# A change to a kernel

A Trainium2 kernel in Tile. Each change is traced through the code before it is run; then its result is given, and at the end why.

## The inputs

From the reference program:

~~~python
D_MODEL = 1024
BATCH = 1
SEQ = 512
DEPTH = 1
HEAD_DIM = 64
BLOCK = 128
EPS = 1e-6
NEG_INF = -1e30
SWA_Q_HEADS = 8
SWA_KV_HEADS = 2
SWA_WINDOW = 128
DIL_PATTERNS = ((128, 1), (512, 4), (2048, 16))
N_DIL = 3
DIL_HEADS = 4
SSM_GROUP = 16
SSM_GROUPS = 32
SSM_WIDTH = SSM_GROUP * SSM_GROUPS
SSM_STATE = 64
DT_MIN = 1e-3
DT_MAX = 1e-1
N_BRANCH = 3
FFN_DIM = 2816
CONV_WIDTH = 3
A_Q = SWA_Q_HEADS * HEAD_DIM
A_KV = SWA_KV_HEADS * HEAD_DIM
B_Q = N_DIL * DIL_HEADS * HEAD_DIM
B_KV = DIL_HEADS * HEAD_DIM
GATE_W = N_BRANCH * D_MODEL
IN_SPLITS = (A_Q, A_KV, A_KV, B_Q, B_KV, B_KV, SSM_WIDTH, GATE_W)
IN_WIDTH = A_Q + 2 * A_KV + B_Q + 2 * B_KV + SSM_WIDTH + GATE_W
kernel_name = "hybrid_swa_dilated_s5_gated_block"
~~~

The reference program's inputs, by name, type and shape:

~~~text
x: float32 [1, 512, 1024]
norm_mix: float32 [1, 1024]
w_in: float32 [1, 1024, 5632]
attn_sinks: float32 [1, 8]
ssm_lambda_re: float32 [1, 32, 64]
ssm_lambda_im: float32 [1, 32, 64]
ssm_log_dt: float32 [1, 32]
ssm_b_re: float32 [1, 32, 64, 16]
ssm_b_im: float32 [1, 32, 64, 16]
ssm_c_re: float32 [1, 32, 16, 64]
ssm_c_im: float32 [1, 32, 16, 64]
ssm_d: float32 [1, 512]
w_glu: float32 [1, 512, 512]
b_glu: float32 [1, 512]
w_branch_a: float32 [1, 512, 1024]
w_branch_b: float32 [1, 256, 1024]
w_branch_c: float32 [1, 512, 1024]
w_out: float32 [1, 1024, 1024]
norm_ffn: float32 [1, 1024]
w_up: float32 [1, 1024, 5632]
conv_w: float32 [1, 3, 5632]
conv_b: float32 [1, 5632]
w_down: float32 [1, 2816, 1024]
norm_final: float32 [1024]
~~~

## The kernel

This version passes the check below. Parts that the changes do not touch are left out, as marked.

~~~python
import math
from contextlib import ExitStack
import concourse.bass as bass
import concourse.tile as tile
from concourse import mybir
from concourse._compat import with_exitstack
from concourse.masks import make_identity
F32 = mybir.dt.float32
F32R = mybir.dt.float32r
I32 = mybir.dt.int32
AF = mybir.ActivationFunctionType
ALU = mybir.AluOpType
AX = mybir.AxisListType
T = 512
DM = 1024
KD = DM // 128
NT = T // 128
FF = 2816
NF = FF // 128
EPS = 1e-6
NEG = -1e30
SCALE = 0.125
C_QA, C_KA, C_VA, C_QD, C_KD, C_VD, C_U, C_G = 0, 512, 640, 768, 1536, 1792, 2048, 2560
# ... lines 24 to 30 left out
):
    nc = tc.nc
    V, S, G, PE, SY = nc.vector, nc.scalar, nc.gpsimd, nc.tensor, nc.sync
    ctx.enter_context(tc.manual_schedule())
    const = ctx.enter_context(tc.tile_pool(name="const", bufs=1))
    st = ctx.enter_context(tc.tile_pool(name="st", bufs=4))
    hp_ = ctx.enter_context(tc.tile_pool(name="hT", bufs=1))
    yp = ctx.enter_context(tc.tile_pool(name="y8k", bufs=3))
    sl = ctx.enter_context(tc.tile_pool(name="sl", bufs=46))
    dr = ctx.enter_context(tc.tile_pool(name="dr", bufs=2, space=bass.MemoryType.DRAM))
    psp = ctx.enter_context(tc.tile_pool(name="psp", bufs=2, space=bass.MemoryType.PSUM))
    PSB = {"mm": 2, "sc": 2, "pt": 2, "o": 2}
    def slot(shape, dt=F32, name="s"):
        return sl.tile(shape, dt, tag="s", name=name)
    def y8(shape, dt=F32, name="y"):
        return yp.tile(shape, dt, tag="y8", name=name)
    def bank(tag, shape=(128, 512), name=None):
        return psp.tile(list(shape), F32, tag=tag, bufs=PSB[tag], name=name or tag)
    def cst(shape, name, dt=F32):
        return const.tile(shape, dt, name=name)
    def copy_act(o, i, scale=None):
        if scale is None:
            S.activation(o, i, AF.Copy)
        else:
            S.activation(o, i, AF.Copy, scale=scale)
    class Chunk:
        def __init__(self, loads, pieces):
            self.loads, self.defs, self.p = loads, pieces, {}
            self.own = pieces[0][2] is not None
        def load(self):
            self.raw = st.tile([128, 2048], F32, tag="raw", bufs=2, name="raw")
            for dst, src in self.loads:
                SY.dma_start(dst(self.raw), src)
        def split(self, i, hi_eng=None, lo_eng=None):
            shape, pairs, mk = self.defs[i]
            hi, lo = (mk or piece)(shape, "whi"), (mk or piece)(shape, "wlo")
            for view, src in pairs:
                r = src(self.raw)
                if hi_eng is None:
                    copy_act(view(hi), r)
                else:
                    hi_eng.tensor_copy(view(hi), r)
                (lo_eng or V).tensor_tensor(view(lo), r, view(hi).bitcast(F32), op=ALU.subtract)
            self.p[i] = (hi, lo)
    def piece(shape, tag):
        return st.tile(shape, F32R, tag=tag, name=tag)
    def full(t):
        return t
    def cols(w, c0):
        def v(r):
            return r[:, :].rearrange("p (k n) -> p k n", n=256)
        c = Chunk([(v, w.rearrange("(k p) n -> p k n", p=128)[:, :, c0:c0 + 256])],
                  [([128, 4, 256], [(lambda t: t[:, :, :], lambda r, i=i: v(r)[:, 4 * i:4 * i + 4, :])], None)
                   for i in range(2)])
        c.get = lambda k, a: tuple(t[:, k % 4, a * 128:a * 128 + 128] for t in c.p[k // 4])
        return c
    def qcols(w, cc):
        def v(r):
            return r[:, :].rearrange("p (k g n) -> p k g n", g=2, n=128)
        def src(r, i, j):
            return v(r)[:, 4 * i:4 * i + 4].rearrange("p k g (j d) -> p k j g d", j=2)[:, :, j, :, :]
# ... lines 92 to 103 left out
        def v(r):
            return r[:, :].rearrange("p (k n) -> p k n", n=n)
# ... lines 106 to 108 left out
        def get(k, a):
            o = a * 128 % pc
            return tuple(t[:, k, o:o + 128] for t in c.p[a * 128 // pc])
# ... lines 112 to 114 left out
        def v(r):
            return r[:, 0:nk * 512].rearrange("p (k n) -> p k n", n=512)
# ... lines 117 to 124 left out
    def mm3(ps, w, xh, xl, first, last):
        wh, wl = w
        PE.matmul(ps, wh, xh, start=first, stop=False)
        PE.matmul(ps, wh, xl, start=False, stop=False)
        PE.matmul(ps, wl, xh, start=False, stop=last)
    def mm3m(ps, xh, xl, w, first, last):
        wh, wl = w
        PE.matmul(ps, xh, wh, start=first, stop=False)
        PE.matmul(ps, xh, wl, start=False, stop=False)
        PE.matmul(ps, xl, wh, start=False, stop=last)
    def tile_mm(ps, w, c, nk, act, o=slice(0, T)):
        for k in range(nk):
            xh, xl = act(k)
            mm3(ps[:, o], w.get(k, c), xh[:, o], xl[:, o], k == 0, k == nk - 1)
    units = []
    plan = {}
    def add(chunk, fn):
        units.append((chunk, fn))
        return len(units) - 1
    def before(u, *fns):
        plan.setdefault(u, []).extend(fns)
    def run(first, live):
        order, last, count = [], {}, {}
        for u, (c, _) in enumerate(units):
            if id(c) not in last:
                order.append(c)
            last[id(c)] = u
            count[id(c)] = count.get(id(c), 0) + 1
        state = {"loaded": 1, "live": live}
        done = [0] * len(order)
        done[0] = len(first.defs)
        def load_to(n):
            while state["loaded"] < min(n, len(order)):
                order[state["loaded"]].load()
                state["loaded"] += 1
        def split_to(ci, n):
            if ci >= len(order):
                return
            c = order[ci]
            while done[ci] < min(n, len(c.defs)):
                if not c.own:
                    if state["live"] == 4:
# ... lines 167 to 169 left out
                done[ci] += 1
            if done[ci] == len(c.defs):
                load_to(ci + 3)
        load_to(3)
        cur, used = -1, {}
        for u, (c, fn) in enumerate(units):
            ci = order.index(c)
            cur = max(cur, ci)
            split_to(ci, 99)
            assert done[ci] == len(c.defs)
            k = used[ci] = used.get(ci, 0) + 1
            if cur + 1 < len(order):
                split_to(cur + 1, -(-len(order[cur + 1].defs) * k // count[id(c)]))
            for f in plan.get(u, []):
                f()
            fn()
            if last[id(c)] == u and not c.own:
                state["live"] -= 4 if c is first else len(c.defs)
    mhalf = cst([128, 1], "mhalf")
    V.memset(mhalf, -0.5)
    warm = cst([128, 1], "warm")
    S.activation(warm, mhalf, AF.Tanh)
    ident = cst([128, 128], "ident")
    make_identity(nc, ident)
    xa = [y8([128, 2, DM], name=f"x{i}") for i in range(2)]
    def load_x(t):
        SY.dma_start(xa[t // 2][:, t % 2, :], x[0, t * 128:(t + 1) * 128, :])
    load_x(0)
    load_x(1)
    vrow = cst([20, 128], "vrow")
    SY.dma_start(vrow[0:8, :], norm_mix.rearrange("o (k p) -> (o k) p", p=128))
    SY.dma_start(vrow[8:16, :], norm_ffn.rearrange("o (k p) -> (o k) p", p=128))
    SY.dma_start(vrow[16:20, :], b_glu.rearrange("o (k p) -> (o k) p", p=128))
    cu = [cols(w_in[0], C_U + c * 256) for c in range(2)]
    cu[0].load()
    load_x(2)
    load_x(3)
    prow = cst([80, 128], "prow")
    V.memset(prow, 0.0)
    lrow = cst([80, 34], "lrow")
    SY.dma_start(prow[0:16, :], lam_re.rearrange("o (q g) p -> (o q) (g p)", g=2))
    SY.dma_start(prow[16:32, :], lam_im.rearrange("o (q g) p -> (o q) (g p)", g=2))
    SY.dma_start(lrow[32:48, 32:34], log_dt.rearrange("o (q g) -> (o q) g", g=2))
    SY.dma_start(lrow[64:80, 0:32], d_skip.rearrange("o (q c) -> (o q) c", c=32))
    cu[1].load()
    braw = [slot([128, 16, 16], name="braw") for _ in range(2)]
    for tl, src in zip(braw, (b_re, b_im)):
        SY.dma_start(tl, src.rearrange("o (q g) p h -> (o g p) q h", g=2))
    craw = [slot([128, 4, 2, 64], name="craw") for _ in range(2)]
    for tl, src in zip(craw, (c_re, c_im)):
        for d in range(2):
            SY.dma_start(tl[:, :, d, :], src.rearrange("o (a b) h p -> (o b h) a p", b=8))
    sink = cst([128, 8], "sink")
    SY.dma_start(sink, attn_sinks.to_broadcast([128, 8]))
    hT = [hp_.tile([128, KD, T], F32R, tag=n, name=n) for n in ("hTh", "hTl")]
    stat = cst([128, 32], "stat")
    def rstd_of(dst, ss):
        V.tensor_scalar(dst, ss, 1.0 / DM, EPS, op0=ALU.mult, op1=ALU.add)
        G.tensor_tensor(dst, dst, mhalf.to_broadcast(list(dst.shape)), op=ALU.pow)
    def to_hT(pair, xs, gcol, dst, tags, hook=lambda kk: None):
        for kk in range(KD // 2):
            pb = bank(tags[kk % len(tags)], (128, 2, 256), name="nt")
            for a in range(2):
                for t in range(2):
                    k = 2 * kk + a
                    PE.transpose(pb[:, a, t * 128:(t + 1) * 128], xs[t](k), ident)
            for a in range(2):
                k = 2 * kk + a
                o = slice(pair * 256, pair * 256 + 256)
                S.activation(dst[0][:, k, o], pb[:, a, :], AF.Copy, scale=gcol[:, k:k + 1])
                V.scalar_tensor_tensor(dst[1][:, k, o], pb[:, a, :], gcol[:, k:k + 1],
                                       dst[0][:, k, o].bitcast(F32), op0=ALU.mult, op1=ALU.subtract)
            hook(kk)
    vcol = cst([128, 20], "vcol")
    bglu_h = cst([128, 4], "bglu_h")
    def square1(t):
        junk = st.tile([128, DM], F32, tag="whi", name="junk")
        S.activation(junk, xa[t // 2][:, t % 2, :], AF.Square, accum_out=stat[:, t:t + 1])
    def scale1(t):
        xv = xa[t // 2][:, t % 2, :]
        rstd_of(stat[:, 4 + t:5 + t], stat[:, t:t + 1])
        V.tensor_scalar(xv, xv, stat[:, 4 + t:5 + t], None, op0=ALU.mult)
    def trans1(pair):
        to_hT(pair, [lambda k, i=i: xa[pair][:, i, k * 128:(k + 1) * 128] for i in range(2)], vcol[:, 0:8], hT,
              ("pt", "sc", "pt", "sc"))
    def h_act(k):
        return hT[0][:, k, :], hT[1][:, k, :]
    P0_, P1_ = slice(0, 256), slice(256, 512)
    uT = [None]
    ups = {}
    def u_first(c):
        for a in range(2):
            ups[c, a] = bank("mm" if c == 0 else "o")
            for wl in range(2):
                for k in range(KD):
                    w, (xh, xl) = cu[c].get(k, a), h_act(k)
                    if wl:
                        PE.matmul(ups[c, a][:, P0_], w[1], xh[:, P0_], start=False, stop=k == KD - 1)
                    else:
                        PE.matmul(ups[c, a][:, P0_], w[0], xh[:, P0_], start=k == 0, stop=False)
                        PE.matmul(ups[c, a][:, P0_], w[0], xl[:, P0_], start=False, stop=False)
    def u_second(c):
        if c == 0:
            uT[0] = y8([128, 4, T], name="uT")
        for a in range(2):
            tile_mm(ups[c, a], cu[c], a, KD, h_act, P1_)
            copy_act(uT[0][:, 2 * c + a, :], ups[c, a])
    maskA = cst([128, 256], "maskA")
    maskB = cst([128, 256], "maskB")
    mask2 = cst([128, 128], "mask2")
    nsink = cst([128, 8], "nsink")
    i32 = cst([128, 32], "i32")
    mod4 = cst([128, 4], "mod4")
    def masks_pool():
        G.memset(maskA, 0.0)
        G.memset(maskB, 0.0)
        for m_, strict in ((maskA, 1), (maskB, 0)):
            G.affine_select(out=m_[:, 128:256], in_=m_[:, 128:256], pattern=[[-1, 128]], base=0,
                            channel_multiplier=1, compare_op=ALU.is_ge, fill=NEG)
            G.affine_select(out=m_[:, 0:128], in_=m_[:, 0:128], pattern=[[1, 128]], base=-strict,
                            channel_multiplier=-1, compare_op=ALU.is_ge, fill=NEG)
    def masks_dve():
        V.tensor_reduce(mod4, ident[:, :].rearrange("p (a b) -> p b a", b=4), axis=AX.X, op=ALU.add)
        V.tensor_scalar(mod4, mod4, -1.0, -NEG, op0=ALU.add, op1=ALU.mult)
        V.tensor_tensor(mask2[:, :].rearrange("p (a b) -> p a b", b=4),
                        maskB[:, 128:256].rearrange("p (a b) -> p a b", b=4),
                        mod4[:, None, :].to_broadcast([128, 32, 4]), op=ALU.min)
        V.tensor_scalar(nsink, sink, -1.0, None, op0=ALU.mult)
        V.tensor_reduce(i32, ident[:, :].rearrange("p (b c) -> p c b", c=32), axis=AX.X, op=ALU.add)
    cnt = [0]
    def tiny(n=16, dt=F32):
        cnt[0] += 1
        return cst([128, n], f"t{cnt[0]}", dt)[:, :]
    def ts(o, i, s1, op0, s2=None, op1=None):
        if op1 is None:
            V.tensor_scalar(o, i, s1, None, op0=op0)
        else:
            V.tensor_scalar(o, i, s1, s2, op0=op0, op1=op1)
        return o
    def stt(o, a, s, b, op0, op1):
        V.scalar_tensor_tensor(o, a, s, b, op0=op0, op1=op1)
        return o
    def tt(o, a, b, op, eng=None):
        (eng or V).tensor_tensor(o, a, b, op=op)
        return o
    MUL, ADD, SUB = ALU.mult, ALU.add, ALU.subtract
    MAGIC = 12582912.0
    def exact_exp(o, i):
        c = ts(tiny(), i, -87.0, ALU.max, 88.0, ALU.min)
        k = ts(tiny(), c, 1.0 / math.log(2.0), MUL, MAGIC, ADD)
        ts(k, k, MAGIC, SUB)
        r = stt(tiny(), k, -0.693359375, c, MUL, ADD)
        stt(r, k, 2.12194440e-4, r, MUL, ADD)
        p = ts(tiny(), r, 1.0 / 5040.0, MUL)
        for f in (720.0, 120.0, 24.0, 6.0, 2.0, 1.0):
            stt(p, p, 1.0 / f, r, ADD, MUL)
        e = tiny(dt=I32)
        ts(e, k, 127.0, ADD, 8388608.0, MUL)
        return stt(o, p, 1.0, e.bitcast(F32), ADD, MUL)
    def exact_sincos(sn, cs, th):
        k = ts(tiny(), th, 2.0 / math.pi, MUL, MAGIC, ADD)
        ts(k, k, MAGIC, SUB)
        r = stt(tiny(), k, -1.5703125, th, MUL, ADD)
        stt(r, k, -4.837512969970703125e-4, r, MUL, ADD)
        stt(r, k, -7.549789948768648e-8, r, MUL, ADD)
        r2 = tt(tiny(), r, r, MUL)
        s = ts(tiny(), r2, -1.9515295891e-4, MUL)
        stt(s, s, 8.3321608736e-3, r2, ADD, MUL)
        stt(s, s, -1.6666654611e-1, r2, ADD, MUL)
        stt(s, s, 1.0, r, ADD, MUL)
        c = ts(tiny(), r2, 2.443315711809948e-5, MUL)
        stt(c, c, -1.388731625493765e-3, r2, ADD, MUL)
        stt(c, c, 4.166664568298827e-2, r2, ADD, MUL)
        stt(c, c, -0.5, r2, ADD, MUL)
        ts(c, c, 1.0, ADD)
        f = ts(tiny(), k, 0.25, MUL, -0.375, ADD)
        ts(f, f, MAGIC, ADD)
        ts(f, f, MAGIC, SUB)
        q = stt(tiny(), f, -4.0, k, MUL, ADD)
        e1, e2, e3 = (ts(tiny(), q, float(v), ALU.is_equal) for v in (1, 2, 3))
        odd = tt(tiny(), e1, e3, ADD)
        even = ts(tiny(), odd, -1.0, MUL, 1.0, ADD)
        sg = tt(tiny(), e2, e3, ADD)
        ts(sg, sg, -2.0, MUL, 1.0, ADD)
        cg = tt(tiny(), e1, e2, ADD)
        ts(cg, cg, -2.0, MUL, 1.0, ADD)
        a, b = tt(tiny(), s, even, MUL), tt(tiny(), c, odd, MUL)
        tt(a, a, b, ADD)
        tt(sn, a, sg, MUL)
        a, b = tt(tiny(), c, even, MUL), tt(tiny(), s, odd, MUL)
        tt(a, a, b, ADD)
        tt(cs, a, cg, MUL)
    def cmul(o, a, b, t, eng=None):
        tt(t[0], a[0], b[0], MUL, eng)
        tt(t[1], a[1], b[1], MUL, eng)
        tt(t[2], a[0], b[1], MUL, eng)
        tt(t[3], a[1], b[0], MUL, eng)
        tt(o[0], t[0], t[1], SUB, eng)
        tt(o[1], t[2], t[3], ADD, eng)
    pcol = cst([128, 80], "pcol")
    lr, li, ld, dcol = pcol[:, 0:16], pcol[:, 16:32], pcol[:, 32:48], pcol[:, 64:80]
    dt_, mag, sn, cs, ar, ai, fr, fi, mag4 = (tiny() for _ in range(9))
    W, Vw, V0, V0b, DI, eb, ea = [], [], [], [], [], [], []
    def bc(v):
        return v[:, :, None].to_broadcast([128, 16, 16])
    def ssm_exp():
        V.tensor_copy(prow[32:48, :].rearrange("q (g p) -> q g p", g=2),
                      lrow[32:48, 32:34, None].to_broadcast([16, 2, 64]))
        V.tensor_copy(prow[64:80, :].rearrange("q (b c) -> q b c", b=4),
                      lrow[64:80, None, 0:32].to_broadcast([16, 4, 32]))
        pp = bank("pt")
        PE.transpose(pp[:, 0:80], prow, ident[0:80, 0:80])
        V.tensor_copy(pcol, pp[:, 0:80])
        exact_exp(dt_, ld)
        exact_exp(mag, tt(tiny(), lr, dt_, MUL))
    def ssm_trig():
        exact_sincos(sn, cs, tt(tiny(), li, dt_, MUL))
        tt(ar, mag, cs, MUL)
        tt(ai, mag, sn, MUL)
        ct = [tiny() for _ in range(4)]
        def csq(a):
            o = (tiny(), tiny())
            cmul(o, a, a, ct, G)
            return o
        pw = [csq(csq((cs, sn)))]
        for _ in range(6):
            pw.append(csq(pw[-1]))
        te, ta = slot([128, 2, 16, 16], name="eb"), slot([128, 2, 16, 8], name="ea")
        tc_ = slot([128, 4, 16, 8], name="esc")
        eb.extend(te[:, i] for i in range(2))
        ea.extend(ta[:, i] for i in range(2))
        for tab, lv, p0 in ((eb, 4, 0), (ea, 3, 4)):
            G.memset(tab[0][:, :, 0:1], 1.0)
            G.memset(tab[1][:, :, 0:1], 0.0)
            for l in range(lv):
                n = 1 << l
                p = [v[:, :, None].to_broadcast([128, 16, n]) for v in pw[p0 + l]]
                cmul([tab[i][:, :, n:2 * n] for i in range(2)], [tab[i][:, :, 0:n] for i in range(2)], p,
                     [tc_[:, i, :, 0:n] for i in range(4)], G)
    wt = []
    def ssm_b():
        nr = ts(tiny(), ar, -1.0, ADD)
        den = tt(tiny(), lr, lr, MUL)
        tmp = tt(tiny(), li, li, MUL)
        tt(den, den, tmp, ADD)
        V.reciprocal(den, den)
        tt(fr, nr, lr, MUL)
        tt(fi, ai, lr, MUL)
        tt(tmp, ai, li, MUL)
        tt(fr, fr, tmp, ADD)
        tt(fr, fr, den, MUL)
        tmp2 = tt(tiny(), nr, li, MUL)
        tt(fi, fi, tmp2, SUB)
        tt(fi, fi, den, MUL)
        tt(mag4, mag, mag, MUL)
        tt(mag4, mag4, mag4, MUL)
        W.append(y8([128, 2, 4, 16, 16], name="W"))
        wt.extend(slot([128, 2, 16, 16], name="wt") for _ in range(2))
        cmul([W[0][:, i, 3] for i in range(2)], [b[:, :, :] for b in braw], [bc(fr), bc(fi)],
             [t[:, i] for t in wt for i in range(2)])
    def ssm_bpow(tau):
        cmul([W[0][:, i, tau] for i in range(2)], [W[0][:, i, tau + 1] for i in range(2)], [bc(ar), bc(ai)],
             [t[:, i] for t in wt for i in range(2)])
    def ssm_c():
        v0 = slot([128, 2, 16, 16], name="V0")
        for i in range(2):
            pb = bank("pt")
            for a in range(4):
                PE.transpose(pb[:, a * 128:(a + 1) * 128], craw[i][:, a].rearrange("r d p -> r (d p)"), ident)
            pbv = pb[:, :].rearrange("p (q g h) -> p q g h", g=2, h=16)
            for g in range(2):
                copy_act(v0[64 * g:64 * g + 64, i], pbv[64 * g:64 * g + 64, :, g, :])
        V0.extend(v0[:, i] for i in range(2))
        DI.append(slot([128, 16, 32], name="DI"))
        tt(DI[0], i32[:, None, :].to_broadcast([128, 16, 32]), dcol[:, :, None].to_broadcast([128, 16, 32]), MUL)
        for i in range(2):
            V0b.append(slot([128, 16, 2, 16], name="V0b"))
            G.memset(V0b[i], 0.0)
            for g in range(2):
                p = slice(64 * g, 64 * g + 64)
                copy_act(V0b[i][p, :, g, :], V0[i][p], scale=None if i == 0 else -1.0)
    def ssm_cpow():
        Vw.append(y8([128, 2, 4, 16, 16], name="Vw"))
        vt = [slot([128, 2, 16, 16], name="vt") for _ in range(2)]
        prev = V0
        for k in range(4):
            nxt = [Vw[0][:, i, k] for i in range(2)]
            cmul(nxt, prev, [bc(ar), bc(ai)], [t[:, i] for t in vt for i in range(2)], G)
            prev = nxt
    BD, INJ, OB, TZ, US = {}, {}, {}, {}, {}
    def expand(dst, src, j, scale=None):
        G.memset(dst, 0.0)
        for g in range(2):
            p = slice(64 * g, 64 * g + 64)
            copy_act(dst[p, :, :, g, :], src[p].rearrange("p k (t j) h -> p t k j h", j=4)[:, :, :, j, :], scale=scale)
    def ssm_bd(j):
        BD[j] = [slot([128, 4, 4, 2, 16], name="bd") for _ in range(2)]
        for i in range(2):
            expand(BD[j][i], W[0][:, i], j)
        US[j] = slot([128, 4, 128], name="us")
        for tau in range(4):
            V.tensor_copy(US[j][32 * tau:32 * tau + 32],
                          uT[0][32 * j:32 * j + 32].rearrange("p t (c a) -> p t c a", a=4)[:, :, :, tau])
    def ssm_inj(j):
        bd = BD.pop(j)
        INJ[j] = [slot([128, 4, 128], name="inj") for _ in range(2)]
        for i in range(2):
            pb = bank("pt")
            for t in range(4):
                PE.transpose(pb[:, t * 128:(t + 1) * 128],
                             bd[i][:, t].rearrange("p k g h -> p (k g h)"), ident)
            copy_act(INJ[j][i][:, :, :], pb[:, :].rearrange("p (t c) -> p t c", t=4))
        pk = bank("o", (128, 4, 32))
        for t in range(4):
            for i in range(2):
                PE.matmul(pk[:, t, :], bd[i][:, t].rearrange("p k g h -> p (k g h)"),
                          V0b[i][:, 4 * t + j].rearrange("p g h -> p (g h)"), start=(i == 0), stop=(i == 1))
        tz = TZ[j] = slot([128, 4, 4, 32], name="tz")
        G.memset(tz, 0.0)
        for ti in range(4):
            for to in range(ti, 4):
                b = 3 - (to - ti)
                o = tz[32 * ti:32 * ti + 32, :, to, :]
                if to == ti:
                    tt(o, pk[96:128, :, :], DI[0][96:128].rearrange("p (t j) c -> p t j c", j=4)[:, :, j, :], ADD)
                else:
                    copy_act(o, pk[32 * b:32 * b + 32, :, :])
    def ssm_ob(j):
        OB[j] = [slot([128, 4, 4, 2, 16], name="ob") for _ in range(2)]
        for i in range(2):
            expand(OB[j][i], Vw[0][:, i], j, None if i == 0 else -1.0)
    yS = []
    Es, Xs, A4s = {}, {}, {}
    def ssm_e(j):
        def v(tab):
            return tab.rearrange("p (t j) b -> p t j b", j=4)[:, :, j, :]
        b = [v(t)[:, :, None, :].to_broadcast([128, 4, 8, 16]) for t in eb]
        a = [v(t)[:, :, :, None].to_broadcast([128, 4, 8, 16]) for t in ea]
        E = [slot([128, 4, 8, 16], name="E") for _ in range(2)]
        t0 = slot([128, 4, 8, 16], name="et")
        tt(E[0], b[0], a[0], MUL, G)
        tt(t0, b[1], a[1], MUL, G)
        tt(E[0], E[0], t0, SUB, G)
        tt(E[1], b[0], a[1], MUL, G)
        tt(t0, b[1], a[0], MUL, G)
        tt(E[1], E[1], t0, ADD, G)
        Es[j] = [e[:, :, :, :].rearrange("p t a b -> p (t a b)") for e in E]
        A4s[j] = slot([128, 4, 128], name="a4")
        V.tensor_copy(A4s[j], mag4.rearrange("p (t j) -> p t j", j=4)[:, :, j:j + 1].to_broadcast([128, 4, 128]))
        V.memset(A4s[j][:, :, 0:1], 0.0)
    def ssm_m1(j):
# ... lines 521 to 536 left out
        V.tensor_tensor_scan(a, a4, zr, 0.0, op0=MUL, op1=ADD)
        V.tensor_tensor_scan(b, a4, zi, 0.0, op0=MUL, op1=ADD)
        X = [slot([128, 4, 128], name="X") for _ in range(2)]
        x3 = slot([128, 512], name="xt")[:, :]
        def sh(v):
            return v.rearrange("p (t c) -> p t c", c=128)[:, :, 0:127]
# ... lines 543 to 551 left out
    def ssm_m2(j):
# ... lines 553 to 555 left out
        py = bank("o", (128, 4, 128))
# ... lines 557 to 561 left out
        for tau in range(4):
# ... lines 563 to 565 left out
            else:
                copy_act(o, py[32 * tau:32 * tau + 32])
    def to_nat(src, name, strided=False):
        pb = bank("pt")
        v = src[:, :].rearrange("p (i r) -> p r i", r=4) if strided else src[:, :].rearrange("p (b i) -> p b i", b=4)
# ... lines 571 to 576 left out
    def proj_unit(chunk, a, key):
        def fn():
            ps = bank("mm")
            tile_mm(ps, chunk, a, KD, h_act)
            proj[key] = slot([128, T], name="pj")
            copy_act(proj[key], ps)
        return add(chunk, fn)
    ya = []
    VA = []
    def attn_a(i):
        nk = 1 if i == 0 else 2
        k0 = 0 if i == 0 else (i - 1) * 128
        mx, nm, l, es = (cst([128, 8], f"{n}{i}") for n in ("mxA", "nmA", "lA", "esA"))
        kA = proj["kA"]
        P = {}
        for jp in range(2):
            pb = [bank("sc", (128, 2, 256)) for _ in range(2)]
            for a in range(2):
                for g in range(2):
                    p = slice(64 * g, 64 * g + 64)
                    PE.matmul(pb[g][:, a, 0:nk * 128], proj["qA", 2 * jp + a][p, i * 128:i * 128 + 128],
                              kA[p, k0:k0 + nk * 128], start=True, stop=True)
            for g in range(2):
                sm = slot([128, 2, 256], name="smA")
                for a in range(2):
                    h = g * 4 + 2 * jp + a
                    P[h] = sm[:, a, 0:nk * 128]
                    V.tensor_tensor_reduce(out=P[h], in0=pb[g][:, a, 0:nk * 128],
                                           in1=maskA[:, 256 - nk * 128:256], scale=1.0, scalar=-3e38,
                                           op0=ADD, op1=ALU.max, accum_out=mx[:, h:h + 1])
            if jp == 0:
                yield
        stt(nm, mx, -SCALE, nsink, MUL, ALU.min)
        tt(es, sink, nm, ADD)
        S.activation(es, es, AF.Exp)
        for h in range(8):
            S.activation(P[h], P[h], AF.Exp, bias=nm[:, h:h + 1], scale=SCALE, accum_out=l[:, h:h + 1])
        tt(l, l, es, ADD)
        V.reciprocal(l, l)
        for h in range(8):
            ts(P[h], P[h], l[:, h:h + 1], MUL)
        yield
        if not ya:
            ya.extend(y8([128, 4, T], F32R, name=f"ya{n}") for n in range(2))
        po = bank("o")
        for kb in range(nk):
            pTs = []
            for g in range(2):
                pb = bank("pt")
                for j in range(4):
                    PE.transpose(pb[:, j * 128:(j + 1) * 128], P[g * 4 + j][:, kb * 128:(kb + 1) * 128], ident)
                pT = slot([128, T], name="pTA")
                copy_act(pT, pb)
                pTs.append(pT)
            yield
            for g in range(2):
                PE.matmul(po[64 * g:64 * g + 64, :], VA[0][:, k0 // 128 + kb, 64 * g:64 * g + 64], pTs[g],
                          start=(kb == 0), stop=(kb == nk - 1), skip_group_check=True)
        pov = po[:, :].rearrange("p (j q) -> p j q", j=4)
        o = slice(i * 128, i * 128 + 128)
        copy_act(ya[0][:, :, o], pov)
        tt(ya[1][:, :, o], pov, ya[0][:, :, o].bitcast(F32), SUB)
        yield
    zh, zl, yc = {}, {}, []
    GC = math.sqrt(2.0 / math.pi)
# ... lines 642 to 651 left out
    def glu_unit(chunk, t):
        def fn():
            if not yc:
                yc.extend(y8([128, 4, T], F32R, name=f"yc{i}") for i in range(2))
            ps = bank("mm")
            tile_mm(ps, chunk, t, 4, lambda k: (zh[k], zl[k]))
            a = slot([128, T], name="gl")
            S.activation(a, ps, AF.Tanh, bias=bglu_h[:, t:t + 1], scale=0.25)
            stt(a, a, 1.0, yS[0][:, t, :], ADD, MUL)
            copy_act(yc[0][:, t, :], a, scale=0.25)
            stt(yc[1][:, t, :], a, 0.25, yc[0][:, t, :].bitcast(F32), MUL, SUB)
        return add(chunk, fn)
    yb = {}
    VB = {}
    def r4(v):
        return v.rearrange("p (i r) -> p r i", r=4)
    def attn_b(hp):
# ... lines 669 to 700 left out
        d1 = dr.tile([T, 4], F32, tag="d1", name="d1")
        nlp = cst([128, 4, 2, 2], f"nlpB{hp}")
        SQ = G
# ... lines 704 to 745 left out
        d2 = dr.tile([T, 2], F32, tag="d2", name="d2")
# ... lines 747 to 796 left out
    m, th = {}, {}
    def gate_unit(chunk, a, b, d):
        def fn():
            ps = bank("mm")
            tile_mm(ps, chunk, a, KD, h_act)
            t = slot([128, T], name="th")
            S.activation(t, ps, AF.Tanh, scale=0.5)
            if b == 0:
                m[d] = t
            else:
                th[b, d] = t
        return add(chunk, fn)
    def gate_chunks(b):
        return [cols(w_in[0], C_G + b * DM + c * 256) for c in range(4)]
    mh, ml = {}, {}
    def branch_unit(chunk, a, nk, act, b, d):
        def fn():
            ps = bank("mm")
            tile_mm(ps, chunk, a, nk, act)
            if b == 0:
                stt(m[d], m[d], 1.0, ps, ADD, MUL)
                return
            t = th.pop((b, d))
            stt(t, t, 1.0, ps, ADD, MUL)
            tt(m[d], m[d], t, ADD, G if b == 1 else V)
            if b == 2:
                mh[d], ml[d] = slot([128, T], F32R, name="mh"), slot([128, T], F32R, name="ml")
                copy_act(mh[d], m[d], scale=0.5)
                stt(ml[d], m[d], 0.5, mh[d][:, :].bitcast(F32), MUL, SUB)
        return add(chunk, fn)
    def branch_units(nk, loads, act, b):
        n = 2048 // nk
        us_ = []
        for c in range(DM // n):
            ch = rows(nk, n, loads(c * n, n))
            for a in range(n // 128):
                us_.append(branch_unit(ch, a, nk, act, b, c * (n // 128) + a))
        return us_
    x1 = []
    acc = {}
    ssq, fss = cst([128, 16], "ssq"), cst([128, 16], "fss")
    xs = {}
    h2 = []
    def h2_act(k):
        return h2[0][:, k, :], h2[1][:, k, :]
    def residual(t, half, ps, sq):
        o = slice(half * 512, half * 512 + 512)
        v = x1[t // 2][:, t % 2, o]
        tt(v, v, ps, ADD)
        S.activation(ps, v, AF.Square, accum_out=sq[:, half * 4 + t:half * 4 + t + 1])
    def rms(t, sq):
# ... lines 848 to 850 left out
        return r
    def out_unit(chunk, pair, half, ci, last):
        def fn():
            if not x1:
                x1.extend(y8([128, 2, DM], name=f"x1{i}") for i in range(2))
                for t in range(NT):
                    SY.dma_start(x1[t // 2][:, t % 2, :], x[0, t * 128:(t + 1) * 128, :])
            toks = (2 * pair, 2 * pair + 1)
            first = ci == (0 if half == 0 else 0)
            order = [(t, k) for k in range(4) for t in toks]
            if first:
                for t in toks:
                    acc[t] = bank(("sc", "o") [half] if pair == 0 else ("sc", "mm")[half], name="acc")
            if ci == 1:
                order = [(t, k) for t in toks for k in range(4)]
            for t, k in order:
                kk = ci * 4 + k
                o = slice(t * 128, t * 128 + 128)
                mm3m(acc[t], mh[kk][:, o], ml[kk][:, o], chunk.get(k), kk == 0, kk == KD - 1)
                if kk == KD - 1:
                    residual(t, half, acc[t], ssq)
                    if last:
                        r = rms(t, ssq)
                        xs[t] = [slot([128, 512], name="xs") for _ in range(2)]
                        for hf in range(2):
                            ts(xs[t][hf], x1[t // 2][:, t % 2, hf * 512:hf * 512 + 512], r, MUL)
        return fn
    def norm2(pair):
        if not h2:
            h2.extend(hp_.tile([128, KD, T], F32R, tag=n, name=n + "2") for n in ("hTh", "hTl"))
        to_hT(pair, [lambda k, x_=xs[2 * pair + i]: x_[k // 4][:, k % 4 * 128:k % 4 * 128 + 128] for i in range(2)],
              vcol[:, 8:16], h2, ("pt", "pt"))
    cpar = cst([128, 4, NF * 2], "cpar")
    cws = []
    def conv_load():
        for i in range(2):
            cws.append(slot([88, 128], name="cw"))
            for a in range(2):
                k = 2 * i + a
                src = conv_w[0, k] if k < 3 else conv_b[0]
                SY.dma_start(cws[i][44 * a:44 * a + 44, :], src.rearrange("(k p) -> k p", p=128))
    def conv_params():
        for i in range(2):
            pb = bank("pt")
            PE.transpose(pb[:, 0:88], cws[i], ident[0:88, 0:88])
            V.tensor_copy(cpar[:, 2 * i:2 * i + 2, :].rearrange("p a k -> p (a k)"), pb[:, 0:88])
    def conv(dst, ps, f):
        S.activation(dst, ps, AF.Identity, bias=cpar[:, 3, f:f + 1], scale=cpar[:, 2, f:f + 1])
        stt(dst[:, 1:T], ps[:, 0:T - 1], cpar[:, 1, f:f + 1], dst[:, 1:T], MUL, ADD)
        stt(dst[:, 2:T], ps[:, 0:T - 2], cpar[:, 0, f:f + 1], dst[:, 2:T], MUL, ADD)
    gh, gl, cc = {}, {}, {}
    fps = {}
    def up_use(c, a, val):
        ps = fps.pop((c, a, val))
        if c not in cc:
            cc[c] = y8([128, 4, T], name="cc")
# ... lines 907 to 916 left out
        copy_act(gh[f], v)
        tt(gl[f], v, gh[f][:, :].bitcast(F32), SUB)
    def up_unit(chunk, c, a, val, o, tag):
        def fn():
            if o.start == 0:
                fps[c, a, val] = bank(tag, name="up")
            tile_mm(fps[c, a, val], chunk, a, KD, h2_act, o)
            if o.stop == T:
                up_use(c, a, val)
        return fn
    gfin = []
    def load_gfin():
        gfin.append(hp_.tile([128, DM], F32, tag="hTh", name="gfin"))
        SY.dma_start(gfin[0], norm_final[None, :].to_broadcast([128, DM]))
    DTAG = (("mm", "mm", "o", "o"), ("sc", "sc", "pt", "pt"))
    def down_unit(chunk, half, k0, n):
        def fn():
            if k0 == 0:
                for t in range(NT):
                    acc[t] = bank(DTAG[half][t], name="acc")
            order = [(t, k) for k in range(n) for t in range(NT)]
            if k0 + n == NF:
                order = [(t, k) for t in range(NT) for k in range(n)]
            for t, k in order:
                o = slice(t * 128, t * 128 + 128)
                kk = k0 + k
                mm3m(acc[t], gh[kk][:, o], gl[kk][:, o], chunk.get(k), kk == 0, kk == NF - 1)
                if kk == NF - 1:
                    residual(t, half, acc[t], fss)
                    if half == 1:
                        r = rms(t, fss)
                        row = x1[t // 2][:, t % 2, :]
                        for hf in range(2):
                            o = slice(hf * 512, hf * 512 + 512)
                            stt(row[:, o], row[:, o], r, gfin[0][:, o], MUL, MUL)
                            SY.dma_start(out[0, t * 128:(t + 1) * 128, o], row[:, o])
        return fn
    masks_pool()
    wup = bank("o", name="wup")
    for i in range(44):
        PE.transpose(wup[:, 0:128], ident, ident)
    square1(0)
    scale1(0)
    square1(1)
    scale1(1)
    pv = bank("o")
    PE.transpose(pv[:, 0:20], vrow, ident[0:20, 0:20])
    V.tensor_copy(vcol, pv[:, 0:20])
    V.tensor_scalar(bglu_h, vcol[:, 16:20], 0.5, None, op0=ALU.mult)
    cu[0].split(0, None, G)
    trans1(0)
    cu[0].split(1, V, V)
    square1(2)
    square1(3)
    u_first(0)
    scale1(2)
    scale1(3)
    cu[1].split(0, V, G)
    cu[1].split(1, V, G)
    trans1(1)
    masks_dve()
    u_first(1)
    u_second(0)
    add(cu[1], lambda: u_second(1))
    for c in range(2):
        ch = qcols(w_in[0], c)
        for a in range(2):
            proj_unit(ch, a, ("qA", 2 * c + a))
    ch = cols(w_in[0], C_KA)
# ... lines 986 to 995 left out
    def loads_a(c0, n):
        v = w_branch_a[0].rearrange("(g j d) n -> g d j n", g=2, j=4)
        return [(lambda r, g=g: r[64 * g:64 * g + 64, :, :], v[g][:, :, c0:c0 + n]) for g in range(2)]
# ... lines 999 to 1015 left out
    branch_units(4, lambda c0, n: [(lambda r: r, wc[:, :, c0:c0 + n])],
                 lambda k: (yc[0][:, k, :], yc[1][:, k, :]), 2)
    u_out = len(units)
    mk = lambda shape, tag: slot(shape, F32R, name="wo")
    ko = [krows(w_out[0], 4 * (i % 2), 4, 512 * (i // 2), mk if i < 2 else None) for i in range(4)]
    for pair, half, last in ((0, 0, False), (0, 1, True), (1, 1, False), (1, 0, True)):
        for ci in range(2):
            add(ko[2 * half + ci], out_unit(ko[2 * half + ci], pair, half, ci, last))
    u_up = len(units)
    for c in range(NF // 2):
        cg, cv = cols(w_up[0], c * 256), cols(w_up[0], FF + c * 256)
        for o in ((P0_, P1_) if c == 0 else (slice(0, T),)):
            for val, ch in enumerate((cg, cv)):
                for a in range(2):
                    add(ch, up_unit(ch, c, a, val, o, ("mm", "o")[val]))
    u_down = len(units)
    for half in range(2):
        k0 = 0
        for n in (2, 4, 4, 4, 4, 4):
            ch = krows(w_down[0], k0, n, half * 512)
            add(ch, down_unit(ch, half, k0, n))
            k0 += n
    def st_(g):
        return lambda: next(g)
    A = [attn_a(i) for i in range(4)]
    B = [attn_b(i) for i in range(2)]
    before(0, ssm_exp)
    before(0, ssm_trig)
    before(0, ssm_b, ssm_c)
    before(1, lambda: ssm_bpow(2), ssm_cpow)
    before(2, lambda: ssm_bpow(1), lambda: ssm_bpow(0))
    before(3, lambda: ssm_bd(0))
    before(4, lambda: ssm_inj(0), lambda: ssm_bd(1), lambda: ssm_e(0))
    before(5, lambda: ssm_inj(1), lambda: ssm_bd(2), lambda: ssm_ob(0))
    before(6, lambda: ssm_inj(2), lambda: ssm_bd(3), lambda: ssm_m1(0), lambda: ssm_e(1))
    before(7, lambda: ssm_inj(3), st_(A[0]), lambda: ssm_ob(1))
    before(8, lambda: VA.append(to_nat(proj["vA"], "VA")), st_(A[0]), lambda: ssm_ob(2), lambda: ssm_ob(3))
    before(9, lambda: ssm_m2(0), lambda: ssm_m1(1), lambda: ssm_e(2))
    before(10, st_(A[0]), st_(A[1]))
    before(11, st_(A[0]), st_(A[1]))
# ... lines 1056 to 1064 left out
    before(21, st_(A[3]), lambda: gelu(1), lambda: VB.setdefault(0, [to_nat(proj["vB", 0], "VB0")]))
    before(22, lambda: gelu(2), lambda: VB[0].append(to_nat(proj["vB", 0], "VB1", True)))
    before(23, lambda: gelu(3), lambda: VB.setdefault(1, [to_nat(proj["vB", 1], "VB0")]))
    before(24, lambda: VB[1].append(to_nat(proj["vB", 1], "VB1", True)))
    for u, h in ((25, 0), (27, 0), (29, 0), (31, 0), (33, 1), (35, 1), (36, 0), (37, 1), (38, 1), (39, 0), (40, 0),
                 (41, 0), (41, 1), (42, 0), (43, 1), (44, 1), (45, 1), (46, 1)):
# ... lines 1071 to 1077 left out
_INS = ['x', 'norm_mix', 'w_in', 'attn_sinks', 'ssm_lambda_re', 'ssm_lambda_im', 'ssm_log_dt', 'ssm_b_re',
        'ssm_b_im', 'ssm_c_re', 'ssm_c_im', 'ssm_d', 'w_glu', 'b_glu', 'w_branch_a', 'w_branch_b', 'w_branch_c',
        'w_out', 'norm_ffn', 'w_up', 'conv_w', 'conv_b', 'w_down', 'norm_final']
_OUTS = [((1, 512, 1024), 'float32')]
def kernel(**inputs):
# ... lines 1083 to 1086 left out
    from concourse.bass_utils import run_bass_kernel_spmd as _run
    nc = _bacc.Bacc("TRN2", target_bir_lowering=False, num_devices=1)
    arrays, args = {}, []
    for name in _INS:
        a = _np.ascontiguousarray(inputs[name])
        arrays[f"in_{name}_dram"] = a
        args.append(nc.dram_tensor(f"in_{name}_dram", a.shape, _mybir.dt.from_np(a.dtype), kind="ExternalInput").ap())
    for i, (shape, dtype) in enumerate(_OUTS):
        dt = _mybir.dt.from_np(_np.dtype(dtype))
        args.append(nc.dram_tensor(f"out_{i}_dram", shape, dt, kind="ExternalOutput").ap())
    with _tile.TileContext(nc) as tc:
# ... lines 1098 to 1101 left out
~~~

## The check

Each version is built for the chip and then run in the instruction-level simulator with its race detector on. The run must end, and the outputs must be finite and agree with the reference within bounds. A version can fail by a data race, a semaphore race, a deadlock, NaN or inf, wrong values, a read of memory that it has not written, or a refusal by the build. The simulator fills memory that was never written with NaN and refuses most reads of bytes that still belong to an earlier tile. Tile gives a tile its slot at its first write; tiles of one tag take their slots in the order in which the code first writes them, while other ready work may be reordered; a deadlock over slots is found when the kernel is built. The race detector takes semaphore waits and drains, with what follows from them, as order. Queue order serves between TensorE's matmuls and transposes, except in the row-tile case below; on another engine it does not order a compute instruction's write after an earlier compute instruction's read, whatever the distance. It also counts as data races, when nothing orders them, two engines on one PSUM bank and 32-partition quadrant, reads included; two matmuls from different row tiles of one tiling mode into one bank and quadrant; and two Pool instructions in which different Q7 cores both read or both write the same 16 partitions, the cores being counted from each operand's start partition. A wait on an engine's compute instruction covers its earlier compute instructions. Most reads of SBUF or PSUM bytes last written under another tensor's name are refused, padding included.

## Change 1, to the kernel above

~~~diff
--- before.py
+++ after.py
@@ -185,6 +185,28 @@
             fn()
             if last[id(c)] == u and not c.own:
                 state["live"] -= 4 if c is first else len(c.defs)
+    queue = []
+    deferring = [False]
+    def emit(fn):
+        if deferring[0]:
+            queue.append(fn)
+        else:
+            fn()
+    def pump(n):
+        for _ in range(min(n, len(queue))):
+            queue.pop(0)()
+    def ts(o, i, s1, op0, s2=None, op1=None):
+        if op1 is None:
+            emit(lambda: V.tensor_scalar(o, i, s1, None, op0=op0))
+        else:
+            emit(lambda: V.tensor_scalar(o, i, s1, s2, op0=op0, op1=op1))
+        return o
+    def stt(o, a, s, b, op0, op1):
+        emit(lambda: V.scalar_tensor_tensor(o, a, s, b, op0=op0, op1=op1))
+        return o
+    def tt(o, a, b, op, eng=None):
+        emit(lambda: (eng or V).tensor_tensor(o, a, b, op=op))
+        return o
     mhalf = cst([128, 1], "mhalf")
     V.memset(mhalf, -0.5)
     warm = cst([128, 1], "warm")
@@ -196,22 +218,24 @@
         SY.dma_start(xa[t // 2][:, t % 2, :], x[0, t * 128:(t + 1) * 128, :])
     load_x(0)
     load_x(1)
-    vrow = cst([20, 128], "vrow")
-    SY.dma_start(vrow[0:8, :], norm_mix.rearrange("o (k p) -> (o k) p", p=128))
-    SY.dma_start(vrow[8:16, :], norm_ffn.rearrange("o (k p) -> (o k) p", p=128))
-    SY.dma_start(vrow[16:20, :], b_glu.rearrange("o (k p) -> (o k) p", p=128))
+    vrow = cst([8, 128], "vrow")
+    SY.dma_start(vrow, norm_mix.rearrange("o (k p) -> (o k) p", p=128))
     cu = [cols(w_in[0], C_U + c * 256) for c in range(2)]
     cu[0].load()
+    prow = cst([48, 128], "prow")
+    lrow = cst([48, 2], "lrow")
+    SY.dma_start(prow[0:16, :], lam_re.rearrange("o (q g) p -> (o q) (g p)", g=2))
+    SY.dma_start(prow[16:32, :], lam_im.rearrange("o (q g) p -> (o q) (g p)", g=2))
+    SY.dma_start(lrow[32:48, :], log_dt.rearrange("o (q g) -> (o q) g", g=2))
     load_x(2)
     load_x(3)
-    prow = cst([80, 128], "prow")
-    V.memset(prow, 0.0)
-    lrow = cst([80, 34], "lrow")
-    SY.dma_start(prow[0:16, :], lam_re.rearrange("o (q g) p -> (o q) (g p)", g=2))
-    SY.dma_start(prow[16:32, :], lam_im.rearrange("o (q g) p -> (o q) (g p)", g=2))
-    SY.dma_start(lrow[32:48, 32:34], log_dt.rearrange("o (q g) -> (o q) g", g=2))
-    SY.dma_start(lrow[64:80, 0:32], d_skip.rearrange("o (q c) -> (o q) c", c=32))
     cu[1].load()
+    vrow2 = cst([48, 128], "vrow2")
+    drow = cst([48, 32], "drow")
+    V.memset(vrow2, 0.0)
+    SY.dma_start(vrow2[0:8, :], norm_ffn.rearrange("o (k p) -> (o k) p", p=128))
+    SY.dma_start(vrow2[8:12, :], b_glu.rearrange("o (k p) -> (o k) p", p=128))
+    SY.dma_start(drow[32:48, :], d_skip.rearrange("o (q c) -> (o q) c", c=32))
     braw = [slot([128, 16, 16], name="braw") for _ in range(2)]
     for tl, src in zip(braw, (b_re, b_im)):
         SY.dma_start(tl, src.rearrange("o (q g) p h -> (o g p) q h", g=2))
@@ -240,7 +264,8 @@
                 V.scalar_tensor_tensor(dst[1][:, k, o], pb[:, a, :], gcol[:, k:k + 1],
                                        dst[0][:, k, o].bitcast(F32), op0=ALU.mult, op1=ALU.subtract)
             hook(kk)
-    vcol = cst([128, 20], "vcol")
+    vcol = cst([128, 8], "vcol")
+    vcol2 = cst([128, 48], "vcol2")
     bglu_h = cst([128, 4], "bglu_h")
     def square1(t):
         junk = st.tile([128, DM], F32, tag="whi", name="junk")
@@ -249,9 +274,9 @@
         xv = xa[t // 2][:, t % 2, :]
         rstd_of(stat[:, 4 + t:5 + t], stat[:, t:t + 1])
         V.tensor_scalar(xv, xv, stat[:, 4 + t:5 + t], None, op0=ALU.mult)
-    def trans1(pair):
+    def trans1(pair, hook):
         to_hT(pair, [lambda k, i=i: xa[pair][:, i, k * 128:(k + 1) * 128] for i in range(2)], vcol[:, 0:8], hT,
-              ("pt", "sc", "pt", "sc"))
+              ("pt", "sc", "pt", "sc"), hook)
     def h_act(k):
         return hT[0][:, k, :], hT[1][:, k, :]
     P0_, P1_ = slice(0, 256), slice(256, 512)
@@ -300,40 +325,31 @@
     def tiny(n=16, dt=F32):
         cnt[0] += 1
         return cst([128, n], f"t{cnt[0]}", dt)[:, :]
-    def ts(o, i, s1, op0, s2=None, op1=None):
-        if op1 is None:
-            V.tensor_scalar(o, i, s1, None, op0=op0)
-        else:
-            V.tensor_scalar(o, i, s1, s2, op0=op0, op1=op1)
-        return o
-    def stt(o, a, s, b, op0, op1):
-        V.scalar_tensor_tensor(o, a, s, b, op0=op0, op1=op1)
-        return o
-    def tt(o, a, b, op, eng=None):
-        (eng or V).tensor_tensor(o, a, b, op=op)
-        return o
     MUL, ADD, SUB = ALU.mult, ALU.add, ALU.subtract
     MAGIC = 12582912.0
+    ex = [tiny() for _ in range(4)]
+    exi = tiny(dt=I32)
     def exact_exp(o, i):
-        c = ts(tiny(), i, -87.0, ALU.max, 88.0, ALU.min)
-        k = ts(tiny(), c, 1.0 / math.log(2.0), MUL, MAGIC, ADD)
+        c, k, r, p = ex
+        ts(c, i, -87.0, ALU.max, 88.0, ALU.min)
+        ts(k, c, 1.0 / math.log(2.0), MUL, MAGIC, ADD)
         ts(k, k, MAGIC, SUB)
-        r = stt(tiny(), k, -0.693359375, c, MUL, ADD)
+        stt(r, k, -0.693359375, c, MUL, ADD)
         stt(r, k, 2.12194440e-4, r, MUL, ADD)
-        p = ts(tiny(), r, 1.0 / 5040.0, MUL)
+        ts(p, r, 1.0 / 5040.0, MUL)
         for f in (720.0, 120.0, 24.0, 6.0, 2.0, 1.0):
             stt(p, p, 1.0 / f, r, ADD, MUL)
-        e = tiny(dt=I32)
-        ts(e, k, 127.0, ADD, 8388608.0, MUL)
-        return stt(o, p, 1.0, e.bitcast(F32), ADD, MUL)
+        ts(exi, k, 127.0, ADD, 8388608.0, MUL)
+        return stt(o, p, 1.0, exi.bitcast(F32), ADD, MUL)
     def exact_sincos(sn, cs, th):
-        k = ts(tiny(), th, 2.0 / math.pi, MUL, MAGIC, ADD)
+        k, r, r2, s = ex
+        ts(k, th, 2.0 / math.pi, MUL, MAGIC, ADD)
         ts(k, k, MAGIC, SUB)
-        r = stt(tiny(), k, -1.5703125, th, MUL, ADD)
+        stt(r, k, -1.5703125, th, MUL, ADD)
         stt(r, k, -4.837512969970703125e-4, r, MUL, ADD)
         stt(r, k, -7.549789948768648e-8, r, MUL, ADD)
-        r2 = tt(tiny(), r, r, MUL)
-        s = ts(tiny(), r2, -1.9515295891e-4, MUL)
+        tt(r2, r, r, MUL)
+        ts(s, r2, -1.9515295891e-4, MUL)
         stt(s, s, 8.3321608736e-3, r2, ADD, MUL)
         stt(s, s, -1.6666654611e-1, r2, ADD, MUL)
         stt(s, s, 1.0, r, ADD, MUL)
@@ -366,26 +382,49 @@
         tt(t[3], a[1], b[0], MUL, eng)
         tt(o[0], t[0], t[1], SUB, eng)
         tt(o[1], t[2], t[3], ADD, eng)
-    pcol = cst([128, 80], "pcol")
-    lr, li, ld, dcol = pcol[:, 0:16], pcol[:, 16:32], pcol[:, 32:48], pcol[:, 64:80]
+    pcol = cst([128, 48], "pcol")
+    lr, li, ld, dcol = pcol[:, 0:16], pcol[:, 16:32], pcol[:, 32:48], vcol2[:, 32:48]
     dt_, mag, sn, cs, ar, ai, fr, fi, mag4 = (tiny() for _ in range(9))
     W, Vw, V0, V0b, DI, eb, ea = [], [], [], [], [], [], []
     def bc(v):
         return v[:, :, None].to_broadcast([128, 16, 16])
-    def ssm_exp():
+    def ssm_cols():
         V.tensor_copy(prow[32:48, :].rearrange("q (g p) -> q g p", g=2),
-                      lrow[32:48, 32:34, None].to_broadcast([16, 2, 64]))
-        V.tensor_copy(prow[64:80, :].rearrange("q (b c) -> q b c", b=4),
-                      lrow[64:80, None, 0:32].to_broadcast([16, 4, 32]))
-        pp = bank("pt")
-        PE.transpose(pp[:, 0:80], prow, ident[0:80, 0:80])
-        V.tensor_copy(pcol, pp[:, 0:80])
+                      lrow[32:48, :, None].to_broadcast([16, 2, 64]))
+        pp = bank("o")
+        PE.transpose(pp[:, 0:48], prow, ident[0:48, 0:48])
+        V.tensor_copy(pcol, pp[:, 0:48])
+    def ssm_cols2():
+        V.tensor_copy(vrow2[32:48, :].rearrange("q (b c) -> q b c", b=4),
+                      drow[32:48, None, :].to_broadcast([16, 4, 32]))
+        pp = bank("o")
+        PE.transpose(pp[:, 0:48], vrow2, ident[0:48, 0:48])
+        V.tensor_copy(vcol2, pp[:, 0:48])
+        V.tensor_scalar(bglu_h, vcol2[:, 8:12], 0.5, None, op0=ALU.mult)
+    def ssm_scalars():
+        deferring[0] = True
         exact_exp(dt_, ld)
         exact_exp(mag, tt(tiny(), lr, dt_, MUL))
-    def ssm_trig():
         exact_sincos(sn, cs, tt(tiny(), li, dt_, MUL))
         tt(ar, mag, cs, MUL)
         tt(ai, mag, sn, MUL)
+        nr = ts(tiny(), ar, -1.0, ADD)
+        den = tt(tiny(), lr, lr, MUL)
+        tmp = tt(tiny(), li, li, MUL)
+        tt(den, den, tmp, ADD)
+        emit(lambda: V.reciprocal(den, den))
+        tt(fr, nr, lr, MUL)
+        tt(fi, ai, lr, MUL)
+        tt(tmp, ai, li, MUL)
+        tt(fr, fr, tmp, ADD)
+        tt(fr, fr, den, MUL)
+        tmp2 = tt(tiny(), nr, li, MUL)
+        tt(fi, fi, tmp2, SUB)
+        tt(fi, fi, den, MUL)
+        tt(mag4, mag, mag, MUL)
+        tt(mag4, mag4, mag4, MUL)
+        deferring[0] = False
+    def ssm_phase():
         ct = [tiny() for _ in range(4)]
         def csq(a):
             o = (tiny(), tiny())
@@ -408,28 +447,15 @@
                      [tc_[:, i, :, 0:n] for i in range(4)], G)
     wt = []
     def ssm_b():
-        nr = ts(tiny(), ar, -1.0, ADD)
-        den = tt(tiny(), lr, lr, MUL)
-        tmp = tt(tiny(), li, li, MUL)
-        tt(den, den, tmp, ADD)
-        V.reciprocal(den, den)
-        tt(fr, nr, lr, MUL)
-        tt(fi, ai, lr, MUL)
-        tt(tmp, ai, li, MUL)
-        tt(fr, fr, tmp, ADD)
-        tt(fr, fr, den, MUL)
-        tmp2 = tt(tiny(), nr, li, MUL)
-        tt(fi, fi, tmp2, SUB)
-        tt(fi, fi, den, MUL)
-        tt(mag4, mag, mag, MUL)
-        tt(mag4, mag4, mag4, MUL)
+        deferring[0] = True
         W.append(y8([128, 2, 4, 16, 16], name="W"))
         wt.extend(slot([128, 2, 16, 16], name="wt") for _ in range(2))
         cmul([W[0][:, i, 3] for i in range(2)], [b[:, :, :] for b in braw], [bc(fr), bc(fi)],
              [t[:, i] for t in wt for i in range(2)])
-    def ssm_bpow(tau):
-        cmul([W[0][:, i, tau] for i in range(2)], [W[0][:, i, tau + 1] for i in range(2)], [bc(ar), bc(ai)],
-             [t[:, i] for t in wt for i in range(2)])
+        for tau in (2, 1, 0):
+            cmul([W[0][:, i, tau] for i in range(2)], [W[0][:, i, tau + 1] for i in range(2)], [bc(ar), bc(ai)],
+                 [t[:, i] for t in wt for i in range(2)])
+        deferring[0] = False
     def ssm_c():
         v0 = slot([128, 2, 16, 16], name="V0")
         for i in range(2):
@@ -443,8 +469,6 @@
         DI.append(slot([128, 16, 32], name="DI"))
         tt(DI[0], i32[:, None, :].to_broadcast([128, 16, 32]), dcol[:, :, None].to_broadcast([128, 16, 32]), MUL)
         for i in range(2):
-            V0b.append(slot([128, 16, 2, 16], name="V0b"))
-            G.memset(V0b[i], 0.0)
             for g in range(2):
                 p = slice(64 * g, 64 * g + 64)
                 copy_act(V0b[i][p, :, g, :], V0[i][p], scale=None if i == 0 else -1.0)
@@ -879,7 +903,7 @@
         if not h2:
             h2.extend(hp_.tile([128, KD, T], F32R, tag=n, name=n + "2") for n in ("hTh", "hTl"))
         to_hT(pair, [lambda k, x_=xs[2 * pair + i]: x_[k // 4][:, k % 4 * 128:k % 4 * 128 + 128] for i in range(2)],
-              vcol[:, 8:16], h2, ("pt", "pt"))
+              vcol2[:, 0:8], h2, ("pt", "pt"))
     cpar = cst([128, 4, NF * 2], "cpar")
     cws = []
     def conv_load():
@@ -951,7 +975,6 @@
                             stt(row[:, o], row[:, o], r, gfin[0][:, o], MUL, MUL)
                             SY.dma_start(out[0, t * 128:(t + 1) * 128, o], row[:, o])
         return fn
-    masks_pool()
     wup = bank("o", name="wup")
     for i in range(44):
         PE.transpose(wup[:, 0:128], ident, ident)
@@ -959,21 +982,29 @@
     scale1(0)
     square1(1)
     scale1(1)
+    masks_pool()
+    for i in range(2):
+        V0b.append(slot([128, 16, 2, 16], name="V0b"))
+        G.memset(V0b[i], 0.0)
     pv = bank("o")
-    PE.transpose(pv[:, 0:20], vrow, ident[0:20, 0:20])
-    V.tensor_copy(vcol, pv[:, 0:20])
-    V.tensor_scalar(bglu_h, vcol[:, 16:20], 0.5, None, op0=ALU.mult)
+    PE.transpose(pv[:, 0:8], vrow, ident[0:8, 0:8])
+    V.tensor_copy(vcol, pv[:, 0:8])
+    ssm_scalars()
     cu[0].split(0, None, G)
-    trans1(0)
+    trans1(0, lambda kk: (ssm_cols() if kk == 1 else None, pump(10) if kk > 1 else None))
     cu[0].split(1, V, V)
     square1(2)
     square1(3)
+    pump(4)
     u_first(0)
     scale1(2)
+    pump(6)
     scale1(3)
+    pump(6)
     cu[1].split(0, V, G)
     cu[1].split(1, V, G)
-    trans1(1)
+    pump(16)
+    trans1(1, lambda kk: pump(8))
     masks_dve()
     u_first(1)
     u_second(0)
@@ -1039,11 +1070,9 @@
         return lambda: next(g)
     A = [attn_a(i) for i in range(4)]
     B = [attn_b(i) for i in range(2)]
-    before(0, ssm_exp)
-    before(0, ssm_trig)
-    before(0, ssm_b, ssm_c)
-    before(1, lambda: ssm_bpow(2), ssm_cpow)
-    before(2, lambda: ssm_bpow(1), lambda: ssm_bpow(0))
+    before(0, ssm_cols2, lambda: pump(99), ssm_c, ssm_b, lambda: pump(6), ssm_cpow)
+    before(1, lambda: pump(9))
+    before(2, lambda: pump(9), ssm_phase)
     before(3, lambda: ssm_bd(0))
     before(4, lambda: ssm_inj(0), lambda: ssm_bd(1), lambda: ssm_e(0))
     before(5, lambda: ssm_inj(1), lambda: ssm_bd(2), lambda: ssm_ob(0))
~~~

### Trace

1. The diff, hunk by hunk.
 - `queue`, `emit` and `pump` are new; `ts`, `stt` and `tt` move up and go through `emit`.
 - Loads: `vrow` shrinks to [8,128], `prow` to [48,128], `lrow` to [48,2]; `vrow2` [48,128] and `drow` [48,32] are new.
 - `vcol` becomes [128,8]; `vcol2` [128,48] is new; `trans1` takes a hook.
 - `exact_exp` and `exact_sincos` share `ex` and `exi`.
 - `pcol` becomes [128,48]; `dcol` reads `vcol2`. `ssm_cols` and `ssm_cols2` each take `bank("o")`, where `ssm_exp` took `bank("pt")`.
 - `ssm_scalars` and `ssm_b` queue their work; `ssm_bpow` folds into `ssm_b`; `ssm_phase` holds the table work.
 - The `V0b` allocation and memset move to the prologue, as does `masks_pool`, now after `scale1(1)`.
 - `norm2` reads `vcol2[:, 0:8]`.
 - Pumps are placed, and the `before(0..2)` plan is rewritten.

2. Do the closures capture values that later change? Each lambda closes over the parameters of its own `ts`, `stt` or `tt` call, and `1.0 / f` is evaluated at that call. `emit(lambda: V.reciprocal(den, den))` closes over `den`, bound once. The captures are right.

3. Are the scalars drained before use? One `exact_exp` queues c, k, k, r, r, p, six steps, exi and o: 14. Two, plus the product, make 29. The angle product and `exact_sincos` make 1+5+5+5+3+1+3+6+8 = 37, giving 66; `ar` and `ai` make 68; the tail from `nr` to `mag4` has 15, so 83. The pumps: kk = 2 and 3 give 20, then 4, 6, 6, 16 reach 52, and four hooks of 8 allow 84. All 83 are issued by the end of `trans1(1)`, and `pump(99)` finds nothing left. First reader of `pcol` is the pump at kk = 2; `ssm_cols` wrote it at kk = 1.

4. Does sharing `ex` lose a live value? The queue is first in, first out, and every item goes to VectorE. The first exponential ends in `dt_`, outside `ex`; the second in `mag`; the sine's argument is its own `tiny()`. In the sine, `s` is `ex[3]` and `c` is a fresh tile. The Trainium skill's VectorE page warns that the drain alone does not make a same-engine read after write safe; these are tracked tile accesses, for which Tile creates the waits. No value is overwritten early.

5. Are the new operands written? `prow` rows 0:16 and 16:32 come from DMAs, rows 32:48 from the copy of `lrow[32:48, :]`, which its DMA wrote. `vrow2` is zeroed whole, then rows 0:8, 8:12 and 32:48 are filled; rows 12:32 are zeros. `drow` is read only at 32:48. Both transposes use `ident[0:48, 0:48]` for 48 input partitions, and columns 0:48 of the output are read. `vcol2` columns 0:8, 8:12 and 32:48 hold norm_ffn, b_glu and the skip, matching `norm2`, `bglu_h` and `dcol`. `dcol` is first read in `ssm_c`, listed after `ssm_cols2`. Contents are sound.

6. Does the deferred `ssm_b` finish before `ssm_bd(0)`? Four `cmul` calls of six operations make 24; the pumps give 6, 9 and 9, all before unit 3. `ssm_cpow` runs at once on GpSimd and needs only `V0`, `ar` and `ai`. `W` is first written in `pump(6)`, ahead of `Vw`, taking slots that `xa` leaves. That place is in order.

7. Now tag "o", with `PSB = {"mm": 2, "sc": 2, "pt": 2, "o": 2}`. First writes in code order: `wup`, `pv`, `pp` of `ssm_cols` at kk = 1. Those three have short lives: `wup` takes slot 0, `pv` slot 1, and `pp` slot 0 again after the warm-up transposes, with its only read being the copy to `pcol`. So `ssm_cols` can run.

8. Next, `u_first(1)`: `ups[c, a] = bank("mm" if c == 0 else "o")`. With c = 1, a = 0 takes one "o" slot and a = 1 the other. Columns 0:256 are written there. The remaining columns and the only read come from `u_second`: `tile_mm(ps..., P1_)` on `ups[c, a]`, then `copy_act(uT[0][:, 2 * c + a, :], ups[c, a])`. The prologue calls `u_second(0)`, which frees the "mm" tiles only. `add(cu[1], lambda: u_second(1))` is the first `add`, hence unit 0. After the prologue both "o" slots are therefore held.

9. Which comes first in unit 0, the plan or the unit? `run` has `for f in plan.get(u, []): f()` and after it `fn()`. The plan begins `before(0, ssm_cols2, ...)`. `ssm_cols2` does `pp = bank("o")` and `PE.transpose(pp[:, 0:48], vrow2, ident[0:48, 0:48])`. This is a third "o" tile, first written while `ups[1, 0]` and `ups[1, 1]` are live, with their last accesses still later in the code.

10. Can the slot come free? `pp` needs `ups[1, 0]` released, which needs the `P1_` matmuls and the ScalarE copy of `u_second(1)`. Those matmuls stand behind the transpose on TensorE. The Trainium skill's TensorE page lets the queue pull only LDWEIGHTS ahead; matmuls, which a PE transpose is too, stay in program order. The transpose waits for the release, and the release waits for matmuls behind the transpose: a cycle. Could the scheduler move the matmuls ahead as ready work? They do not depend on `pp`, so an unrestricted schedule could. The kernel, though, enters `tc.manual_schedule()`, whose name says the written order is kept. Only the builder's behaviour there could save it.

11. Did the removed code have this? `ssm_exp` used `bank("pt")`, whose tiles in `trans1` are read at once, so nothing was held. `ssm_c` still uses "pt" and is not affected. The tag switch with the new position is what makes the cycle.

12. `V0b` memsets move before `ssm_c`, and its copies write over zeros; `masks_pool` still precedes `masks_dve`. Both are in order.

13. Weighing: arithmetic, draining and operands hold. The one fault is the third "o" bank requested before unit 0 releases the two held ones, certain under written order. It is met when slots are assigned, before any number is produced. The forecast is a deadlock found by the build, with remaining doubt only over whether the scheduler moves `u_second(1)` ahead.

Verdict before the run: it deadlocks (chance of passing: 14 in 100).

### Result

The version deadlocked.

~~~text
DeadlockException: Deadlock detected!
Tile raw_718 (needed by I-719, InstDMACopy from kernel.py::63) is waiting for a slot of tag 'raw' (without tag= or offset=, a tile's tag is its name) of pool 'st' (bufs=2); all of that tag's slots are held by raw_588, raw_591.
Tile o_595 (needed by I-596, InstMatmult from kernel.py::401) is waiting for a slot of tag 'o' (without tag= or offset=, a tile's tag is its name) of pool 'psp' (bufs=2); all of that tag's slots are held by o_487, o_512.
If the tiles on a line above must be live at the same time, raise bufs= for their tag or give some of them another tag.
  line 1126, in kernel: with _tile.TileContext(nc) as tc:
~~~

## Trying a fix

Steps 8 to 10 found it: o_595 is `pp` of `ssm_cols2`, I-596 its transpose; o_487 and o_512 are `ups[1, 0]` and `ups[1, 1]`. The raw_718 line likely only follows. `pp` needs a tag with no held tile there: "pt", as step 11 says of `ssm_exp`.

~~~diff
--- before.py
+++ after.py
@@ -398,5 +398,5 @@
         V.tensor_copy(vrow2[32:48, :].rearrange("q (b c) -> q b c", b=4),
                       drow[32:48, None, :].to_broadcast([16, 4, 32]))
-        pp = bank("o")
+        pp = bank("pt")
         PE.transpose(pp[:, 0:48], vrow2, ident[0:48, 0:48])
         V.tensor_copy(vcol2, pp[:, 0:48])
~~~

The "pt" tiles of `trans1(1)` have all their readers earlier in the code, so the transpose gets a slot without `u_second(1)`, and the "o" cycle is gone. `ssm_cols` may keep "o", since it runs before `u_first(1)`. No bank is added, and in the code `ssm_c` takes "pt" only after the copy to `vcol2`. The remaining risk is a later fault that the deadlock hid, in the moved slots or the left-out lines; it looks small. Chance of passing: 85 in 100.

The patched version passed the check.

The run confirms that the tag was the fault and that the raw_718 wait went with it; the check passed, and the patched version was not run on a chip. The patch cures the fault. It gives up only the use of "o" in `ssm_cols2`, whose transpose now shares the "pt" slots with `trans1(1)` and `ssm_c`. `ssm_cols` needs no mending.

## Why change 1 failed

The rule comes from the code and the message: with `"o": 2`, a third tile of that tag can be written only after an earlier one has had its last access. Before the change two things kept it: `ssm_exp` took "pt" ahead of unit 0's `fn()`, and the norm_ffn and b_glu columns went through `pv`, an "o" tile read before `u_first(1)` filled both slots.

On a chip. The build stops while the instructions are being ordered, so no program exists and nothing reaches a chip.

The trace in hindsight. The forecast was right. Steps 8 to 10 decided it.

Step 11 is false in "The tag switch with the new position is what makes the cycle", as said of `ssm_exp`: `before(0, ssm_exp)` already stood ahead of unit 0's `fn()`, and the patched version keeps `ssm_cols2` there, so at that place the tag alone makes it.

Step 10 rested on a guess from the name `tc.manual_schedule()`; the result settles that `u_second(1)` was not moved ahead.

The counts 29, 37, 83, 84 and 24 recount correctly. Step 1 is false in saying that `masks_pool` moves to the prologue: the call already stood there, before `wup`, and only moves later within it. It is also false in saying that `exact_exp` and `exact_sincos` share `exi`: they share `ex`, and only `exact_exp` uses `exi`. Neither touches the verdict. The trace did not foresee the raw_718 line. The passing run showed no second fault.

To carry over. When a helper that takes a tile by tag is moved or given another tag, count the tiles of that tag still live at its call, including those whose last access stands in code issued after it, against that tag's `bufs`.
